# A change to a kernel

A Trainium2 kernel in raw Bass. Each change is traced through the code before it is run; then its result is given, and at the end why.

## The inputs

From the reference program:

~~~python
D_MODEL = 1024
BATCH = 1
SEQ = 128
DEPTH = 2
DEC_BATCH = 1
DEC_SEQ = 512
PAST_LEN = 128
GRID_W = 64
HEAD_DIM = 64
N_HEADS = 8
N_KV_HEADS = 2
GROUP = N_HEADS // N_KV_HEADS
ATTN_W = N_HEADS * HEAD_DIM
KV_W = N_KV_HEADS * HEAD_DIM
WINDOW = 128
BLOCK = 128
HY_W = 512
FILT_EMB = 33
FILT_BANDS = (FILT_EMB - 1) // 2
FILT_HIDDEN = 64
D_FF = 2816
CONV_W = 3
ROPE_BASE = 10000.0
LN_EPS = 1e-5
DEEPNORM_ALPHA = (2 * DEPTH) ** 0.25
DEEPNORM_BETA = (8 * DEPTH) ** -0.25
IN_COLS = ATTN_W + 2 * KV_W + 3 * HY_W + 2 * D_MODEL
SPLITS = [ATTN_W, ATTN_W + KV_W, ATTN_W + 2 * KV_W, ATTN_W + 2 * KV_W + 3 * HY_W,
          ATTN_W + 2 * KV_W + 3 * HY_W + D_MODEL]
kernel_name = 'hybrid_dit_swa_hyena_deepnorm_step'
~~~

The reference program's inputs, by name, type and shape:

~~~text
x_prompt: float32 [1, 128, 1024]
x_sample: float32 [1, 512, 1024]
cache_k: float32 [1, 2, 128, 2, 64]
cache_v: float32 [1, 2, 128, 2, 64]
c: float32 [1, 1024]
c_ctx: float32 [1024]
w_ada: float32 [2, 1024, 6144]
b_ada: float32 [2, 6144]
w_in: float32 [2, 1024, 4352]
attn_sink: float32 [2, 8]
hy_conv_w: float32 [2, 3, 1536]
hy_conv_b: float32 [2, 1536]
filt_w1: float32 [2, 33, 64]
filt_b1: float32 [2, 64]
filt_freq1: float32 [2, 64]
filt_w2: float32 [2, 64, 64]
filt_b2: float32 [2, 64]
filt_freq2: float32 [2, 64]
filt_w3: float32 [2, 64, 1024]
hy_bias: float32 [2, 512]
w_pa: float32 [2, 512, 1024]
w_pb: float32 [2, 512, 1024]
w_out: float32 [2, 1024, 1024]
ln1_g: float32 [2, 1024]
ln1_b: float32 [2, 1024]
w_up: float32 [2, 1024, 5632]
ffn_conv_w: float32 [2, 3, 2816]
ffn_conv_b: float32 [2, 2816]
w_down: float32 [2, 2816, 1024]
ln2_g: float32 [2, 1024]
ln2_b: float32 [2, 1024]
~~~

## The kernel

This version passes the check below. Parts that the changes do not touch are left out, as marked.

~~~python
import math
from contextlib import ExitStack
import numpy as np
import concourse.bass as bass
from concourse import mybir
F32 = mybir.dt.float32
F32R = mybir.dt.float32r
BF16 = mybir.dt.bfloat16
ACT = mybir.ActivationFunctionType
ALU = mybir.AluOpType
P = 128
D_MODEL, DEPTH = 1024, 2
SEQ, DEC_SEQ, PAST = 128, 512, 128
HD, NH, NKV = 64, 8, 2
HY_W, D_FF = 512, 2816
ALPHA = (2 * DEPTH) ** 0.25
LN_EPS = 1e-5
KD = D_MODEL // P
NB = (SEQ + DEC_SEQ) // P
ROW = SEQ + DEC_SEQ + 4
HALF = ROW // 2
C0, L0 = 1, SEQ + 3
CTX, LAT = slice(C0, C0 + SEQ), slice(L0, L0 + DEC_SEQ)
NFF = D_FF // P
FH = NFF // 2
NHY = HY_W // P
CHUNK = 2048
ADA_STEPS = 6 * D_MODEL // 256
ADA_FIRST = 2 * D_MODEL // 256
ADA_EARLY = 4
# ... lines 31 to 39 stand in the diff
        + [("up", FH + j) for j in range(FH)] + [("down", KD + m) for m in range(KD)])
NG = len(GEMM)
EARLY = 4
WIDTH = {"pa": EARLY * 512, "q": 2048, "k": 1024, "v": 1024, "z": 2048, "gate": 2048, "proj": 1024, "out": 2048,
# ... lines 44 to 60 left out
HALVED = [0, 1] + [at_g("gate", m) for m in range(1, EARLY + 1)] + [at_g("up", 0), at_g("up", 1)]
# ... lines 62 to 71 left out
PAR = {}
# ... lines 73 to 78 left out
FEAT = 33
NT = 2 * (SEQ + DEC_SEQ)
PAIRS = 5
# ... lines 82 to 87 left out
KV_SPACE = 3 * HY_W + 16
EVENTS = dict(
    params_in=16, trig_in=16, mod_done=6, w_hi=NG, w_split=NG, w_hi_first=len(HALVED), w_split_first=len(HALVED),
    h_hi=5 * KD, h_ready=4 * KD, hg_ready=KD, x_scaled=2 * KD,
    qkv_mm=10, qkv_out=10, rot_mm=5, rot_out=5, vt_mm=2, vt_out=4,
# ... lines 93 to 99 stand in the diff
    act_hi=22, act_ready=22, down_mm=32, down_out=32, sq_out=22, sum1_out=16, sum2_out=16,
    mean_mm=4, mean_sq=4, stat_mm=4, ln_var=4, ln_sqrt=4, ln_rstd=4, ln_mid=4 * KD, ln_norm=4 * KD,
    mod_ffn=1, pads_h=3, pads_at=1, kv_dma=32, dve_order=1, act_order=1, pool_order=1,
)
CREDIT = dict(w_split=2, down_mm=2, m_ready=1)
# ... lines 105 to 123 left out
class Counts:
# ... lines 125 to 129 left out
    def raised(self, event):
        self.n[event] = self.n.get(event, 0) + 1
        return 1
    def slot_of(self, g):
        return (self.layer * NG + g) % 2
    def due(self, event, n):
        return self.layer * EVENTS[event] + CREDIT.get(event, 0) + n
    def prev(self, event, n):
        return (self.layer - 1) * EVENTS[event] + CREDIT.get(event, 0) + n
    def now(self, event):
        return CREDIT.get(event, 0) + self.n[event]
# ... lines 141 to 143 left out
def _program(nc, A):
    st = ExitStack()
    sem = {n: st.enter_context(nc.semaphore(n)) for n in EVENTS}
# ... lines 147 to 153 stand in the diff
    def sb(name, shape, dt=F32, where=st):
        return where.enter_context(nc.sbuf_tensor(name, shape, dt))
# ... lines 156 to 160 left out
    ident = sb("ident", [P, P])
# ... lines 162 to 173 left out
    with ExitStack() as s:
        prod = sb("prod", [P, 2, HY_W], F32, s)
# ... lines 176 to 188 left out
    with ExitStack() as s:
# ... lines 190 to 203 left out
        xu = sb("xu", [P, NHY, ROW], F32, s)
# ... lines 205 to 217 left out
        with ExitStack() as s2:
            gsp = sb("g_spec", [P, 3, 2, HY_W], F32, s2)
            yhi = sb("y_hi", [P, 2, 2, HY_W], F32R, s2)
            ylo = sb("y_lo", [P, 2, 2, HY_W], F32R, s2)
            ureg = sb("u_blocks", [P, 4, HY_W], F32, s2)
            with ExitStack() as s3:
                ufold = sb("u_fold", [P, 4, HY_W], F32, s3)
            early = sb("attn_projected", [P, EARLY, ROW], F32, s2)
# ... lines 226 to 250 left out
    with ExitStack() as s:
        vhi0 = sb("filter_hi", [P, 10, HY_W], F32R, s)
        vlo0 = sb("filter_lo", [P, 10, HY_W], F32R, s)
        gst = sb("g_rows_out", [P, PAIRS, 2, HY_W], F32, s)
# ... lines 255 to 261 stand in the diff
        w2 = sb("w2", [P, P], F32, s)
        mlpv = sb("mlp_vec", [P, 4], F32, s)
        freq = sb("sine_turns_freq", [P, 2], F32, s)
    g_kept = nc.dram_tensor("g_kept", (DEPTH, P, PAIRS, 2, HY_W), F32, kind="Internal").ap()
    def mlo(d):
        return mla[:, d, :] if d < KD - 2 else mlb[:, d - KD + 2, :]
    gp = st.enter_context(nc.psum_tensor("gemm_psum", [P, 4, 512], F32))
    ax = st.enter_context(nc.psum_tensor("aux_psum", [P, 4, 512], F32))
# ... lines 270 to 273 left out
    ut_bank = lambda b: gp[:, b, :] if b < 2 else ax[:, (3, 0, 1)[b - 2], :]
    ot_bank = lambda b: gp[:, 2, :] if b + 1 < NB else ax[:, 2, :]
    spec_bank = lambda r: ax[:, r, :] if r < 2 else gp[:, r % 4, :]
    ROPE_ORDER = [4, 0, 1, 2, 3]
    mlp_bank = lambda lay, n: ax[:, 3 * lay + n, :] if 3 * lay + n < 4 else gp[:, 3 * lay + n - 2, :]
    def two(row):
        return row.rearrange("p (a b) -> p a b", a=2)
# ... lines 281 to 286 stand in the diff
    vrow = scf[:, 0:ROW]
    parc = lambda name, i: par[:, PAR[name] + i:PAR[name] + i + 1]
# ... lines 289 to 301 left out
    n_of, chunk_done = {}, []
    for kind, i in GEMM:
# ... lines 304 to 313 left out
        else:
            ev = kind + "_mm"
            n_of[ev] = n_of.get(ev, 0) + (1 if kind == "proj" and i < EARLY else 2)
            chunk_done.append((ev, n_of[ev]))
    gF = at_g("F", 0)
# ... lines 319 to 328 stand in the diff
    def early_bank(n, hf):
        where, at = EARLY_BANKS[n]
        return (gp, ax)[where][:, at + hf, 0:HALF]
# ... lines 332 to 338 stand in the diff
    GS_V = [0, 1, 6, 7, 8, 9, 2, 3, 4, 5]
    US_V = [0, 2, 3, 4, 5, 6, 7, 8, 9]
# ... lines 341 to 344 left out
    mm, tr = nc.tensor.matmul, nc.tensor.transpose
    block = st.enter_context(nc.Block())
    @block.sync
    def _(sp):
        lane = Counts(None)
        due = lane.due
        for dst, src in ((w1, "w1"), (feat, "feat"), (mlpv, "mlpv"), (w2, "w2")):
            sp.dma_start(dst[:, :], A[src]).then_inc(sem["mlp_in"], 16)
        sp.dma_start(cs[:, :, :], A["cond"]).then_inc(sem["cond_in"], 16)
        sp.dma_start(ident[:, :], A["ident"]).then_inc(sem["ident_in"], 16)
        sp.wait_ge(sem["mlp_in"], 16 * 4)
        for n, (L, what, i) in enumerate(STREAM):
# ... lines 357 to 369 left out
                    sp.wait_ge(sem["w_split"], NG * before[0] + CREDIT["w_split"] + before[2] + 1)
            if what == "pre":
                src, w = A[f"F{i}"], (F0_BLOCKS, F1_BLOCKS)[i] * P
# ... lines 373 to 387 left out
    def _(pe):
        pe.sem_inc(sem["down_mm"], CREDIT["down_mm"])
        def ada(c):
# ... lines 391 to 400 left out
            for i in range(4):
                kk = 4 * (c % 2) + i
                last = mm(gp[0:2, gi % 2, :], cs[:, kk, :], w[:, 512 * i:512 * (i + 1)],
# ... lines 404 to 412 left out
        def filter_rows(l, n0, n1):
            for n in range(n0, n1):
# ... lines 415 to 417 left out
                at = P * n if n < 2 else (2 * P if n % 2 == 0 else 2 * P + DEC_SEQ) + P * (n // 2 - 1)
                mm(ax[:, i % 4, :], h2T[:, at:at + P], w3[:, l, HY_W * (n % 2):HY_W * (n % 2 + 1)],
                   start=True, stop=True).then_inc(sem["filt_mm"], 1)
        def g_spectrum(l, pair_):
            places, s = G_V[pair_], PRE_SLOT[0 if pair_ < 3 else 1]
            at = GSP_PAIRS.index(pair_)
            pe.wait_ge(sem["gs_ready"], 10 * l + (2, 6, 6, 10, 10)[at])
            for o in range(2):
                r = 10 * l + 2 * at + o
                if r >= LATE_ROWS + 2:
                    pe.wait_ge(sem["gsp_late"], r - 1 - LATE_ROWS)
# ... lines 429 to 435 stand in the diff
                                  start=kb == 0 and n == 0, stop=kb == len(places) - 1 and n == 2)
                last.then_inc(sem["gsp_mm"], 1)
# ... lines 438 to 470 left out
        for pair_ in GSP_PAIRS[1:]:
# ... lines 472 to 474 left out
        due, raised, now, slot_of = lane.due, lane.raised, lane.now, lane.slot_of
        def tile(g, c, blocks, off, moving, event, ready=None):
# ... lines 477 to 491 left out
        def tile_half(g, c, blocks, off, moving, event, hf, ready=None):
# ... lines 493 to 501 left out
        def tile_both(g, c, blocks, off, moving, event, ready=None):
# ... lines 503 to 523 left out
                        pe.wait_ge(sem["w_split"], due("w_split", g + 1))
# ... lines 525 to 573 left out
                pe.wait_ge(sem["w_split"], due("w_split", g + 1))
# ... lines 575 to 577 left out
                        pe.wait_ge(sem["w_split"], due("w_split", g + 1))
# ... lines 579 to 581 left out
        def qk(b, n0, n1):
            for n in range(n0, n1):
                j, gr = n // 2, n % 2
# ... lines 585 to 588 left out
                at = 0
                for kd, f, m in KEYS[b]:
                    rhs = {"own": lambda: k[pr, 0, CTX], "ctx": lambda: kcT[pr, :],
                           "lat": lambda: k[pr, 0, L0 + P * f:L0 + P * (f + m)]}[kd]()
                    last = mm(ax[:, n % 4, at:at + P * m], q[pr, j, tok(b)], rhs, start=True, stop=True)
                    at += P * m
                last.then_inc(sem["qk_mm"], raised("qk_mm"))
        def p_transposed(b, n):
            pe.wait_ge(sem["exp_out"], due("exp_out", NH * b + n + 1))
            for kb in range(len(key_blocks[b])):
                last = tr(pt_bank(n)[:, P * kb:P * (kb + 1)], sc[:, n, P * kb:P * (kb + 1)], ident[:, :])
            last.then_inc(sem["pt_mm"], raised("pt_mm"))
        def pv(b, n):
# ... lines 602 to 605 left out
            for kb, (kd, i) in enumerate(key_blocks[b]):
                v = cache_v if kd == "ctx" else vtok[:, 0 if kd == "own" else 1 + i, :]
                last = mm(ax[:, 2, HD * n:HD * (n + 1)], p_t(n)[:, P * kb:P * (kb + 1)],
                          v[:, HD * (n % 2):HD * (n % 2 + 1)], start=kb == 0, stop=kb == nk - 1)
            last.then_inc(sem["pv_mm"], raised("pv_mm"))
        def to_features(b):
            pe.wait_ge(sem["osb_out"], due("osb_out", b + 1))
            for j in range(4):
                last = tr(ot_bank(b)[:, P * j:P * (j + 1)], osb[:, P * j:P * (j + 1)], ident[:, :])
# ... lines 615 to 621 stand in the diff
            for kk in range(4):
                for i, (w, a) in enumerate(((whi, ath), (whi, atl), (wlo, ath))):
                    for hf in range(2):
                        last = mm(early_bank(n, hf), w[s][:, P * (4 * n + kk):P * (4 * n + kk + 1)], a[:, kk, half(hf)],
                                  start=kk == 0 and i == 0, stop=kk == 3 and i == 2)
            last.then_inc(sem["pa_mm"], raised("pa_mm"))
        def spectrum(pair_, places):
            s = slot_of(gF if pair_ < 3 else gF1)
            nk = len(places)
            for o in range(2):
                r = 2 * pair_ + o
# ... lines 633 to 639 stand in the diff
                                  start=kb == 0 and n == 0, stop=kb == nk - 1 and n == 2)
# ... lines 641 to 654 stand in the diff
            pe.wait_ge(sem["sum1_out"], at("sum1_out", sum_i(w, KD - 2, h)))
            pe.wait_ge(sem["sum2_out"], at("sum2_out", sum_i(w, KD - 2, h)))
            ev, n = ("out_out", out_i(KD - 1, h)) if w == 0 else ("down_out", down_i(1, KD - 1, h))
            pe.wait_ge(sem[ev], at(ev, n))
            mm(ax[:, h, 0:HALF], ones[:, :], sums[:, 0, half(h)], start=True, stop=False)
            mm(ax[:, h, 0:HALF], ones[:, :], x[:, KD - 1, half(h)], start=False, stop=True)\
                .then_inc(sem["mean_mm"], raised("mean_mm"))
            pe.wait_ge(sem["sq_out"], at("sq_out", sq_i(w, KD - 1, h)))
# ... lines 663 to 665 left out
        for L in range(DEPTH):
# ... lines 667 to 669 left out
                    pe.wait_ge(sem["gsp_late"], 5 + p_)
# ... lines 671 to 681 left out
            def rotated(at):
                r = ROPE_ORDER[at]
                pe.wait_ge(sem["qkv_out"], due("qkv_out", 5 + r))
                src = q[:, r, LAT] if r < 4 else k[:, 0, LAT]
# ... lines 686 to 688 left out
            pe.wait_ge(sem["w_split"], due("w_split", 5))
# ... lines 690 to 705 left out
                pe.wait_ge(sem["w_split"], due("w_split", 6 + b))
# ... lines 707 to 736 left out
            pe.wait_ge(sem["us_ready"], due("us_ready", 1))
            pe.wait_ge(sem["ut_out"], due("ut_out", 5))
            spectrum(0, U_V[0])
            pe.wait_ge(sem["z_acc"], due("z_acc", 12))
            for p_ in range(1, 3):
                pe.wait_ge(sem["us_ready"], due("us_ready", 1 + 2 * p_))
                spectrum(p_, U_V[p_])
            pe.wait_ge(sem["w_split"], due("w_split", gA + 1))
            pe.wait_ge(sem["pads_at"], due("pads_at", 1))
            pe.wait_ge(sem["at_lo"], due("at_lo", NB))
# ... lines 747 to 778 stand in the diff
                pe.wait_ge(sem["w_split"], due("w_split", g + 2))
                if m >= EARLY:
                    tile(g + 1, 0, 4, 0, lambda kk, lo: (atl if lo else ath)[:, kk, :], "proj_mm")
                hy_in = lambda kk: pe.wait_ge(sem["hy_ready"], due("hy_ready", kk + 1))
                tile(g + 1, int(m >= EARLY), 4, 4 * P * (m >= EARLY), lambda kk, lo: (hyl if lo else hyh)[:, kk, :], "proj_mm",
# ... lines 784 to 788 left out
                pe.wait_ge(sem["w_split"], due("w_split", g + 1))
# ... lines 790 to 797 left out
                        pe.wait_ge(sem["w_split"], due("w_split", g + 1))
# ... lines 799 to 823 left out
                    pe.wait_ge(sem["w_split"], due("w_split", g + 1))
# ... lines 825 to 829 left out
                        pe.wait_ge(sem["w_split"], due("w_split", g + 1))
# ... lines 831 to 838 left out
    def _(act):
        lane = Counts("act_order")
        due, raised, now, slot_of = lane.due, lane.raised, lane.now, lane.slot_of
        run = nc.scalar.activation
# ... lines 843 to 847 left out
        for dst, src in ((mask_in, "mask"), (rot, "rot"), (ones, "ones")):
# ... lines 849 to 863 left out
                act.wait_ge(sem["gs_src"], 10 * l + n + 1)
                if l:
                    act.wait_ge(sem["gsp_mm"], GS_FREE[n])
                elif n >= 2:
                    act.wait_ge(sem["ada_mm"], 2 if n < 6 else 4)
                run(vhi0[:, GS_V[n], :], src, ACT.Copy).then_inc(sem["gs_hi"], 1)
# ... lines 870 to 872 left out
                act.wait_ge(sem["gsp_mm"], 10 * l + r + 1)
                if l and r == 0:
                    act.wait_ge(sem["g_spill"], 16 * PAIRS)
                run(gst[:, pair_, r % 2, :], gp[:, 2 + r % 2, :], ACT.Copy).then_inc(sem["gsp_out"], 1)
# ... lines 877 to 906 left out
        def split(g):
            s = slot_of(g)
            n = width(g)
            st_ = STEP[(lane.layer, "g", g)]
            act.wait_ge(sem[f"raw{st_ % 2}"], 16 * (st_ // 2 + 1))
            if g >= 2:
                ev, m = chunk_done[g - 2]
                act.wait_ge(sem[ev], due(ev, m))
            elif lane.layer:
                act.wait_ge(sem["down_mm"], due("down_mm", g - 1))
            else:
                act.wait_ge(sem["gsp_mm"], (16, 20)[g])
            run(whi[s][:, 0:n], raw[st_ % 2][:, 0:n], ACT.Copy).then_inc(sem["w_hi"], raised("w_hi"))
# ... lines 920 to 929 left out
                act.wait_ge(sem["gsp_mm"], (16, 20)[g])
            for c, event in enumerate(("w_hi_first", "w_hi")):
                run(whi[s][:, w * c:w * (c + 1)], raw[st_ % 2][:, w * c:w * (c + 1)], ACT.Copy).then_inc(sem[event], raised(event))
        def hi(dst, src, ready, n, event):
            act.wait_ge(sem[ready], due(ready, n))
            run(dst, src, ACT.Copy).then_inc(sem[event], raised(event))
# ... lines 936 to 992 left out
        for L in range(DEPTH):
# ... lines 994 to 1024 left out
                act.wait_ge(sem["g_spill"], 16 * PAIRS * DEPTH)
# ... lines 1026 to 1068 left out
                act.wait_ge(sem["ut_mm"], due("ut_mm", b + 1))
                run(ureg[:, b - 1, :] if b else uctx[:, :], ut_bank(b), ACT.Copy).then_inc(sem["ut_out"], raised("ut_out"))
            def u_hi(a, b):
                for n in range(a, b):
                    src = uctx[:, :] if n == 0 else ufold[:, n - 1, :] if n < 5 else ureg[:, n - 5, :]
# ... lines 1074 to 1085 left out
            split(gA)
            u_hi(5, 9)
# ... lines 1088 to 1113 stand in the diff
                if d >= 2:
                    act.wait_ge(sem["hg_ready"], due("hg_ready", d - 1))
                for gr, cols_ in enumerate((CTX, LAT)):
                    run(hsrc[:, d % 2, cols_], x[:, d, cols_], ACT.Identity, bias=mod[:, SH1 + d, gr:gr + 1],
                        scale=mod[:, SC1 + d, gr:gr + 1]).then_inc(sem["act_order"], raised("act_order"))
                act.wait_ge(sem["act_order"], now("act_order"))
                run(hhi[:, d, :], hsrc[:, d % 2, :], ACT.Copy).then_inc(sem["h_hi"], raised("h_hi"))
# ... lines 1121 to 1230 left out
    def _(dve):
        lane = Counts("dve_order")
        due, raised, now, slot_of = lane.due, lane.raised, lane.now, lane.slot_of
        V = nc.vector
        TT, TS, STT = V.tensor_tensor, V.tensor_scalar, V.scalar_tensor_tensor
# ... lines 1236 to 1256 left out
            dve.wait_ge(sem["gs_hi"], 10 * l + n + 1)
            TT(vlo0[:, v, :], src, f32(vhi0[:, v, :]), ALU.subtract).then_inc(sem["gs_ready"], 1)
# ... lines 1259 to 1298 left out
                    dve.wait_ge(sem["gs_src"], 10 * l + m + 1)
                elif l:
                    dve.wait_ge(sem["gs_ready"], 10)
# ... lines 1302 to 1310 left out
                    dve.wait_ge(sem["gs_ready"], 10 * l + 1)
                if m >= 2:
                    dve.wait_ge(sem["gs_ready"], 10 * l + m)
                dve.wait_ge(sem["filt_out"], 10 * l + 2 * m + 2)
                TT(ssum[:, max(m - 1, 0), :], fprod[:, 0, :], fprod[:, 1, :], ALU.add)\
                    .then_inc(sem["gs_src" if m == 0 else "filt_order"], 1)
                TT(dreg[:, m % 2, :], fprod[:, 0, :], fprod[:, 1, :], ALU.subtract).then_inc(sem["gs_src"], 1)
# ... lines 1318 to 1323 left out
            dve.wait_ge(sem["gs_src"], 10 * l + 6)
# ... lines 1325 to 1327 left out
                    dve.wait_ge(sem["gs_ready"], 10 * l + 5 + n)
                TT(fprod[:, n % 2, :], ssum[:, a, :], ssum[:, b, :], op).then_inc(sem["gs_src"], 1)
# ... lines 1330 to 1353 left out
                dve.wait_ge(sem["gsp_mm"], 10 + r + 1)
                V.tensor_copy(gst[:, GSP_PAIRS[r // 2], r % 2, :], gp[:, 2 + r % 2, :]).then_inc(sem["gsp_late"], 1)
        def split(g):
            s, n = slot_of(g), width(g)
            dve.wait_ge(sem["w_hi"], due("w_hi", g + 1))
            TT(wlo[s][:, 0:n], raw[STEP[(lane.layer, "g", g)] % 2][:, 0:n], f32(whi[s][:, 0:n]), ALU.subtract).then_inc(sem["w_split"], raised("w_split"))
# ... lines 1360 to 1366 left out
        def lo(dst, src, hi_, event_hi, n, event):
            dve.wait_ge(sem[event_hi], due(event_hi, n))
            TT(dst, src, f32(hi_), ALU.subtract).then_inc(sem[event], raised(event))
# ... lines 1370 to 1375 left out
            TT(tmp, sc_, wide(b), ALU.mult).then_inc(sem["dve_order"], raised("dve_order"))
            dve.wait_ge(sem["dve_order"], now("dve_order"))
            TT(sh, sh, tmp, ALU.add).then_inc(sem["dve_order"], raised("dve_order"))
# ... lines 1379 to 1383 left out
                        dve.wait_ge(sem["dve_order"], now("dve_order"))
                    STT(acc[:, 1:ROW - 1], z[:, a:a + ROW - 2], w(tap), acc[:, 1:ROW - 1],
                           ALU.mult, ALU.add).then_inc(sem[event if tap else "dve_order"], raised(event if tap else "dve_order"))
# ... lines 1387 to 1403 left out
            TT(row, row, trig[:, 0, :], ALU.mult).then_inc(sem["dve_order"], raised("dve_order"))
            TT(tmp, ax[:, at % 4, :], trig[:, 1, :], ALU.mult).then_inc(sem["dve_order"], raised("dve_order"))
            dve.wait_ge(sem["dve_order"], now("dve_order"))
# ... lines 1407 to 1423 left out
            STT(small[:, 8:16], small[:, 0:8], HD ** -0.5, sink, ALU.mult, ALU.max).then_inc(sem["dve_order"], raised("dve_order"))
            dve.wait_ge(sem["dve_order"], now("dve_order"))
            TS(small[:, 16:24], small[:, 8:16], -1.0, None, ALU.mult).then_inc(sem["dve_order"], raised("dve_order"))
# ... lines 1427 to 1432 left out
            TT(small[:, 48:56], small[:, 40:48], small[:, 32:40], ALU.add).then_inc(sem["dve_order"], raised("dve_order"))
            dve.wait_ge(sem["dve_order"], now("dve_order"))
            V.reciprocal(small[:, 56:64], small[:, 48:56]).then_inc(sem["dve_order"], raised("dve_order"))
# ... lines 1436 to 1458 left out
                dve.wait_ge(sem["dve_order"], now("dve_order"))
# ... lines 1460 to 1469 left out
                    .then_inc(sem[event if last else "dve_order"], raised(event if last else "dve_order"))
# ... lines 1471 to 1493 left out
                .then_inc(sem["dve_order"], raised("dve_order"))
            dve.wait_ge(sem["dve_order"], now("dve_order"))
# ... lines 1496 to 1527 left out
        for L in range(DEPTH):
# ... lines 1529 to 1561 left out
            def u_lo(a, b):
                for n in range(a, b):
                    src = uctx[:, :] if n == 0 else ufold[:, n - 1, :]
# ... lines 1565 to 1567 left out
            dve.wait_ge(sem["ut_out"], due("ut_out", 5))
            for n in range(4):
                a, b, op = ((0, 2, ALU.add), (1, 3, ALU.add), (0, 2, ALU.subtract), (1, 3, ALU.subtract))[n]
                TT(ufold[:, n, :], ureg[:, a, :], ureg[:, b, :], op).then_inc(sem["us_src"], raised("us_src"))
            dve.wait_ge(sem["us_src"], now("us_src"))
            u_lo(1, 3)
            x0_tap(1, 0)
# ... lines 1575 to 1581 stand in the diff
                dve.wait_ge(sem["usp_mm"], due("usp_mm", 2 * p_ + 1))
                TT(prod[:, 0, :], ur, gr, ALU.mult).then_inc(sem["dve_order"], raised("dve_order"))
                if p_:
                    dve.wait_ge(sem["y_ready"], due("y_ready", 2 * p_))
                TT(us[:, 0, :], ur, gi, ALU.mult).then_inc(sem["usp_out"], raised("usp_out"))
                dve.wait_ge(sem["usp_mm"], due("usp_mm", 2 * p_ + 2))
                TT(us[:, 1, :], ui, gr, ALU.mult).then_inc(sem["dve_order"], raised("dve_order"))
                TT(prod[:, 1, :], ui, gi, ALU.mult).then_inc(sem["usp_out"], raised("usp_out"))
                dve.wait_ge(sem["dve_order"], now("dve_order"))
                dve.wait_ge(sem["usp_out"], now("usp_out"))
                real = p_ < 2
                TT(us[:, 0, :], us[:, 0, :], us[:, 1, :], ALU.add).then_inc(sem["dve_order" if real else "y_src"], raised("dve_order" if real else "y_src"))
                if real:
                    dve.wait_ge(sem["dve_order"], now("dve_order"))
                    V.tensor_copy(us[0:1, 0, :], prod[0:1, 1, :]).then_inc(sem["y_src"], raised("y_src"))
                dve.wait_ge(sem["y_src"], now("y_src"))
                TT(us[:, 1, :], prod[:, 0, :], prod[:, 1, :], ALU.subtract).then_inc(sem["dve_order" if real else "y_src"], raised("dve_order" if real else "y_src"))
                if real:
                    dve.wait_ge(sem["dve_order"], now("dve_order"))
                    V.tensor_copy(us[0:1, 1, :], prod[0:1, 0, :]).then_inc(sem["y_src"], raised("y_src"))
# ... lines 1602 to 1616 stand in the diff
            for d in range(3):
# ... lines 1618 to 1625 stand in the diff
            for j in range(NHY):
                TT(xu[:, j, LAT], xu[:, j, LAT], x0c[:, j, LAT], ALU.mult).then_inc(sem["hy_src"], raised("hy_src"))
# ... lines 1628 to 1758 left out
    def _(pool):
        lane = Counts("pool_order")
        due, raised, now, slot_of = lane.due, lane.raised, lane.now, lane.slot_of
        G = nc.gpsimd
# ... lines 1763 to 1776 left out
        def h_lo(base, h, d):
            n = base + KD * h + d + 1
            pool.wait_ge(sem["h_hi"], due("h_hi", n + KD if base else n))
            G.tensor_tensor(hlo[:, d, half(h)], hsrc[:, d % 2, half(h)], f32(hhi[:, d, half(h)]), ALU.subtract)\
                .then_inc(sem["h_ready"], raised("h_ready"))
        def g_spill(l, n):
            if 10 * l + 2 * n >= LATE_ROWS:
# ... lines 1784 to 1790 stand in the diff
            pool.wait_ge(sem[ev], due(ev, n + (h is None)))
            if m > 1:
                pool.wait_ge(sem["sum1_out"], now("sum1_out"))
            G.tensor_tensor(sums[:, 0, cols_], x[:, 0, cols_] if m == 1 else sums[:, 0, cols_], x[:, m, cols_], ALU.add)\
                .then_inc(sem["sum1_out"], raised("sum1_out"))
        for L in range(DEPTH):
            lane.start(L)
            if L == 0:
                pool.dma_start(par[:, 0:NPAR], A["par"][L]).then_inc(sem["params_in"], 16)
                pool.wait_ge(sem["consts_in"], 16 * 3)
                G.tensor_copy(mask[:, :], mask_in[:, :]).then_inc(sem["mask_done"], 1)
                pool.dma_start(crow[:, :, :], A["cond_rows"]).then_inc(sem["cond_rows_in"], 16)
                pool.wait_ge(sem["mask_done"], 1)
# ... lines 1804 to 1809 stand in the diff
                    for d in range(KD):
# ... lines 1811 to 1818 stand in the diff
            zero_pads([f32(ath[:, :, :]), f32(atl[:, :, :])], "pads_at")
            pool.wait_ge(sem["vt_out"], due("vt_out", 4))
# ... lines 1821 to 1824 left out
            pool.wait_ge(sem["g_spill"], 16 * PAIRS * DEPTH)
            pool.dma_start(gsp[:, 0:2], g_kept[L, :, 0:2]).then_inc(sem["g_first_in"], 16)
# ... lines 1827 to 1882 left out
def _dft_constants():
    def forward(freqs, n_in, length):
        ang = 2 * np.pi * np.outer(np.arange(n_in), freqs) / length
        return np.cos(ang), -np.sin(ang)
# ... lines 1887 to 1893 stand in the diff
    ev, od = forward(2 * kk, SEQ, NC), forward(2 * kk + 1, SEQ, NC)
    ny = np.cos(np.pi * np.arange(SEQ))
    evi = ev[1].copy()
    evi[:, 0] = ny
    ctx = [np.hstack([ev[0], zero]), np.hstack([zero, od[0]]), np.hstack([evi, zero]), np.hstack([zero, od[1]])]
    br, bi = back(np.concatenate([2 * kk, 2 * kk + 1]), SEQ, NC)
    br[0] /= 2
# ... lines 1901 to 1927 stand in the diff
    out["ones"] = np.ones((P, P), np.float32)
# ... lines 1929 to 1943 left out
    def times(L):
# ... lines 1945 to 1951 left out
        back = (L - np.arange(L)) % L
        wback = window[back].copy()
        wback[0] = 0.0
# ... lines 1955 to 1964 stand in the diff
    out = {}
    D = DEPTH
# ... lines 1967 to 1981 left out
    pa = np.asarray(i["w_pa"]).reshape(D, NH, HD, D_MODEL)[:, heads].reshape(D, 512, D_MODEL)
# ... lines 1983 to 1990 left out
    first = w_ada[0, :, :2 * D_MODEL].reshape(2, 4, P, 4, 512)
# ... lines 1992 to 2020 left out
def kernel(**inputs):
# ... lines 2022 to 2025 left out
    A = {n: nc.dram_tensor("in_" + n, a.shape, mybir.dt.from_np(a.dtype), kind="ExternalInput").ap()
# ... lines 2027 to 2029 left out
    for n, s in outs.items():
        A[n] = nc.dram_tensor("res_" + n, s, F32, kind="ExternalOutput").ap()
# ... lines 2032 to 2036 left out
~~~

## The check

Each version is built for the chip and then run in the instruction-level simulator with its race detector on. The run must end, and the outputs must be finite and agree with the reference within bounds. A version can fail by a data race, a semaphore race, a deadlock, NaN or inf, wrong values, a read of memory that it has not written, or a refusal by the build. The simulator fills memory that was never written with NaN and refuses most reads of bytes that still belong to an earlier tile.

## Change 1, to the kernel above

~~~diff
--- before.py
+++ after.py
@@ -31,9 +31,9 @@
 ADA_ROWS = 6
 ADA_GROUP = D_MODEL // 256
 DOWN_W = FH * P
-F0_BLOCKS, F1_BLOCKS = 14, 16
+F0_BLOCKS, F1_BLOCKS = 12, 10
 GEMM = ([("q", 0), ("q", 1), ("k", 0), ("v", 0)] + [("z", i) for i in range(6)]
-        + [("F", 0), ("pa", 0), ("I", 0), ("F", 1), ("I", 1)]
+        + [("F", 0), ("pa", 0), ("F", 1), ("I", 0)]
         + [x for m in range(KD) for x in (("gate", m), ("proj", m))]
         + [("out", i) for i in range(4)]
         + [("up", j) for j in range(FH)] + [("down", m) for m in range(KD)]
@@ -93,7 +93,7 @@
     z_mm=12, z_raw=12, z_acc=12, z_out=12, xu_ready=4,
     qk_mm=40, qk_out=40, soft_m=5, exp_out=40,
     pt_mm=40, pt_act=20, pt_dve=20, pv_mm=40, osb_out=5, ot_mm=5, at_hi=5, at_lo=5,
-    ut_mm=5, ut_out=5, us_src=4, us_hi=9, us_ready=5, us_rest=4, usp_mm=10, usp_out=10,
+    ut_mm=5, ut_out=5, us_src=4, us_hi=9, us_ready=5, us_rest=4, usp_mm=10, usp_out=10, odd_out=2,
     y_src=10, y_hi=10, y_ready=10, cinv_mm=1, cinv_out=1, linv_mm=4, hy_src=4, hy_hi=4, hy_ready=4,
     gate_mm=16, gate_out=16, pa_mm=EARLY, pa_out=EARLY, proj_mm=16 - EARLY, proj_out=16 - EARLY, m_src=8, m_hi=8, m_ready=8,
     out_mm=16, out_out=16, up_mm=48, up_raw=24, up_acc=24, up_taps=22, up_gelu=22, up_out=22,
@@ -147,7 +147,7 @@
     for n in ("raw0", "raw1", "ada_mm", "row_first", "col_mm", "ada_t",
               "cond_rows_in", "cond_rows", "gsp_late", "b_next_in", "cond_in", "x_in", "mlp_in", "consts_in", "x_zero",
               "w3_in", "w3_next_in", "ada_in0", "ada_in1", "ada_in2", "ada_in3", "win_first_in", "win_rest_in", "pre_hi", "pre_split", "filt_mm", "filt_out", "filt_order",
-              "gs_src", "gs_hi", "gs_ready", "gsp_mm", "gsp_out", "g_spill", "g_first_in", "g_mid_in", "g_odd_in", "g_last_in",
+              "gs_src", "g_halves", "gs_hi", "gs_ready", "gsp_mm", "gsp_out", "g_spill", "g_first_in", "g_mid_in", "g_odd_in", "g_last_in",
               "cond_ready", "mod_next", "aff_ffn", "aff_next", "x_norm", "ident_in", "mlp_mm", "mlp_arg", "mlp_sin", "mlp_order", "mask_done",
               "y_dma"):
         sem[n] = st.enter_context(nc.semaphore(n))
@@ -255,7 +255,9 @@
         rows0 = sb("mod_rows_first", [P, 2 * D_MODEL], F32, s)
         h1T = sb("h1T", [P, NT], F32, s)
         h2T = sb("h2T", [P, NT], F32, s)
-        feat = sb("feat", [FEAT, NT], F32, s)
+        with ExitStack() as s2:
+            feat = sb("feat", [FEAT, NT], F32, s2)
+        g_first = sb("g_first_half", [P, 2, HY_W], F32, s)
         dreg = sb("d_block", [P, 2, HY_W], F32, s)
         ada_out = sb("ada_products", [P, D_MODEL], F32, s)
         w1 = sb("w1", [FEAT, P], F32, s)
@@ -281,6 +283,9 @@
     def tok(b):
         at = C0 if b == 0 else L0 + P * (b - 1)
         return slice(at, at + P)
+    def u_cols(b):
+        at = L0 + 2 * P * ((b - 1) // 2) + (b - 1) % 2
+        return CTX if b == 0 else slice(at, at + 2 * P - 1, 2)
     f32 = lambda ap: ap.bitcast(F32)
     AG1, AG2 = small[:, 64:64 + 2 * KD], small[:, 64 + 2 * KD:64 + 4 * KD]
     scf = sc[:, :, :].rearrange("p a b -> p (a b)")
@@ -319,10 +324,10 @@
     STREAM = stream()
     STEP = {item: n for n, item in enumerate(STREAM)}
     gA = gF + 1
-    gI, gF1, gI1, gG = gA + 1, gA + 2, gA + 3, gA + 4
-    chunk_done[gF:gG] = [("cinv_mm", 1), ("pa_mm", EARLY), ("linv_mm", 2), ("usp_mm", 10), ("linv_mm", 4)]
+    gF1, gI, gG = gA + 1, gA + 2, gA + 3
+    chunk_done[gF:gG] = [("usp_mm", 6), ("pa_mm", EARLY), ("usp_mm", 10), ("linv_mm", 4)]
     G_SLOT = [0, 1, 2, 0, 1]
-    EARLY_BANKS = [(1, 2), (1, 0), (1, 0), (0, 2)]
+    EARLY_BANKS = [(1, 2), (1, 0), (1, 2), (1, 0)]
     FIRST_AT = {3: 0, 2: 1, 0: 2}
     def v_part(pl, lo):
         return v_first[:, FIRST_AT[pl], int(lo), :] if pl in FIRST_AT else (vlo if lo else vhi)[:, pl, :]
@@ -332,7 +337,7 @@
     def early_pair(n):
         where, at = EARLY_BANKS[n]
         return (gp, ax)[where][:, at:at + 2, 0:HALF]
-    G_V = [(0, 1), (2, 3), (4, 5), (6, 7, 8, 9), (6, 7, 8, 9)]
+    G_V = [(0, 1), (2, 3), (4, 5), (6, 8), (7, 9)]
     U_V = [(0, 0)] + G_V[1:]
     GSP_PAIRS = [0, 3, 4, 1, 2]
     Y_SLOT = [0, 1, 0, 1, 0]
@@ -429,7 +434,7 @@
                 elif r >= 2:
                     pe.wait_ge(sem["gsp_out"], r - 1)
                 for kb, pl in enumerate(places):
-                    blk = (4 * pair_ + 2 * o + kb) if pair_ < 3 else (8 * (pair_ - 3) + 4 * o + kb)
+                    blk = 4 * (pair_ % 3) + 2 * o + kb
                     cols_ = slice(P * blk, P * (blk + 1))
                     for n, (w, v) in enumerate(((whi, vhi0), (whi, vlo0), (wlo, vhi0))):
                         last = mm(gp[:, 2 + r % 2, :], w[s][:, cols_], v[:, pl, :],
@@ -615,7 +620,7 @@
             last.then_inc(sem["ot_mm"], raised("ot_mm"))
         def u_transposed(b):
             for j in range(NHY):
-                last = tr(ut_bank(b)[:, P * j:P * (j + 1)], xu[:, j, tok(b)], ident[:, :])
+                last = tr(ut_bank(b)[:, P * j:P * (j + 1)], xu[:, j, u_cols(b)], ident[:, :])
             last.then_inc(sem["ut_mm"], raised("ut_mm"))
         def attn_projected(n):
             s = slot_of(gA)
@@ -633,7 +638,7 @@
                 if r >= 6:
                     pe.wait_ge(sem["usp_out"], due("usp_out", r - 3))
                 for kb, pl in enumerate(places):
-                    blk = (4 * pair_ + 2 * o + kb) if pair_ < 3 else (8 * (pair_ - 3) + 4 * o + kb)
+                    blk = 4 * (pair_ % 3) + 2 * o + kb
                     cols_ = slice(P * blk, P * (blk + 1))
                     for n, (w, lo) in enumerate(((whi, False), (whi, True), (wlo, False))):
                         last = mm(spec_bank(r), w[s][:, cols_], v_part(pl, lo),
@@ -641,14 +646,19 @@
                 last.then_inc(sem["usp_mm"], raised("usp_mm"))
         def inverse(pair_, slot, first, final):
             ys = Y_SLOT[pair_]
+            parts = lambda ap: ap if pair_ < 3 else ap.rearrange("p (a t) -> p a t", a=2)
+            def out(j):
+                if pair_ < 3:
+                    return ax[:, j, 256 * (pair_ - 1):256 * pair_]
+                return ax[:, j, :].rearrange("p (a b t) -> p a b t", a=2, b=2)[:, :, pair_ - 3, :]
             for o in (1, 0):
                 pe.wait_ge(sem["y_ready"], due("y_ready", 2 * pair_ + 2 - o))
                 for j in (3, 0, 1, 2):
                     if first and o and j == 2:
                         pe.wait_ge(sem["cinv_out"], due("cinv_out", 1))
-                    at = 512 * (2 * ((pair_ - 1) % 2) + o)
+                    at = 256 * (2 * (pair_ - 1) + o)
                     for n, (y, w) in enumerate(((yhi, whi), (yhi, wlo), (ylo, whi))):
-                        last = mm(ax[:, j, :], y[:, ys, o, P * j:P * (j + 1)], w[slot][:, at:at + 512],
+                        last = mm(out(j), y[:, ys, o, P * j:P * (j + 1)], parts(w[slot][:, at:at + 256]),
                                   start=first and o == 1 and n == 0, stop=final and o == 0 and n == 2)
             last.then_inc(sem["linv_mm"], raised("linv_mm"))
         def ln_stats(w, h, at):
@@ -747,32 +757,27 @@
             attn_projected(0)
             pe.wait_ge(sem["usp_out"], due("usp_out", 2))
             attn_projected(1)
+            for n in (2, 3):
+                pe.wait_ge(sem["pa_out"], due("pa_out", n - 1))
+                attn_projected(n)
+            pe.wait_ge(sem["w_split"], due("w_split", gF1 + 1))
             pe.wait_ge(sem["y_ready"], due("y_ready", 2))
-            pe.wait_ge(sem["pa_out"], due("pa_out", 1))
-            s = slot_of(gF)
+            pe.wait_ge(sem["pa_out"], due("pa_out", 3))
+            s = slot_of(gF1)
             for j in range(NHY):
                 for o in range(2):
-                    cols_ = slice(P * (12 + o), P * (13 + o))
+                    cols_ = slice(P * (8 + o), P * (9 + o))
                     for n, (y, w) in enumerate(((yhi, whi), (yhi, wlo), (ylo, whi))):
                         last = mm(ax[:, 2, P * j:P * (j + 1)], y[:, 0, o, P * j:P * (j + 1)], w[s][:, cols_],
                                   start=o == 0 and n == 0, stop=o == 1 and n == 2)
             last.then_inc(sem["cinv_mm"], raised("cinv_mm"))
-            pe.wait_ge(sem["pa_out"], due("pa_out", 2))
-            attn_projected(2)
-            pe.wait_ge(sem["usp_out"], due("usp_out", 4))
-            attn_projected(3)
+            pe.wait_ge(sem["us_rest"], due("us_rest", 4))
+            spectrum(3, U_V[3])
+            spectrum(4, U_V[4])
             pe.wait_ge(sem["w_split"], due("w_split", gI + 1))
-            pe.wait_ge(sem["pa_out"], due("pa_out", 3))
-            inverse(1, slot_of(gI), True, False)
-            pe.wait_ge(sem["w_split"], due("w_split", gF1 + 1))
-            pe.wait_ge(sem["us_rest"], due("us_rest", 4))
             pe.wait_ge(sem["pa_out"], due("pa_out", 4))
-            spectrum(3, U_V[3])
-            inverse(2, slot_of(gI), False, False)
-            spectrum(4, U_V[4])
-            pe.wait_ge(sem["w_split"], due("w_split", gI1 + 1))
-            inverse(3, slot_of(gI1), False, False)
-            inverse(4, slot_of(gI1), False, True)
+            for pair_ in range(1, PAIRS):
+                inverse(pair_, slot_of(gI), pair_ == 1, pair_ == PAIRS - 1)
             for m in range(KD):
                 g = at_g("gate", m)
                 h_gemm(g, 2, "gate_mm", m == 0)
@@ -1088,26 +1093,28 @@
             def early_row(n):
                 act.wait_ge(sem["pa_mm"], due("pa_mm", n + 1))
                 run(two(early[:, n, :]), early_pair(n), ACT.Copy).then_inc(sem["pa_out"], raised("pa_out"))
+            act.wait_ge(sem["usp_mm"], due("usp_mm", 4))
+            split(gF1)
             for p_ in range(PAIRS):
-                if p_ == 0:
-                    act.wait_ge(sem["usp_mm"], due("usp_mm", 4))
                 for o in range(2):
                     if p_ == 2:
                         act.wait_ge(sem["cinv_mm"], due("cinv_mm", 1))
                     if p_ >= 3:
                         act.wait_ge(sem["linv_mm"], due("linv_mm", p_ - 2))
-                    hi(yhi[:, Y_SLOT[p_], 1 - o, :], us[:, o, :], "y_src", 2 * p_ + o + 1, "y_hi")
+                    src = us[:, o, :] if p_ < 3 else (us, prod)[o][:, p_ - 3, :]
+                    hi(yhi[:, Y_SLOT[p_], 1 - o, :], src, "y_src", 2 * p_ + o + 1, "y_hi")
                 if p_ == 0:
                     early_row(0)
                     early_row(1)
-                    split(gI)
                 if p_ == 1:
                     early_row(2)
                     early_row(3)
-                    split(gF1)
-                if p_ == 3:
-                    split(gI1)
-            split(gG)
+                    split(gI)
+                if p_ == 2:
+                    for o in range(2):
+                        act.wait_ge(sem["usp_mm"], due("usp_mm", 7 + o))
+                        run(ureg[:, 2 * o, :], spec_bank(6 + o), ACT.Copy).then_inc(sem["odd_out"], raised("odd_out"))
+                    split(gG)
             act.wait_ge(sem["usp_mm"], due("usp_mm", 10))
             act.wait_ge(sem["pads_h"], due("pads_h", 2))
             for d in range(KD):
@@ -1575,7 +1582,7 @@
             u_lo(3, 5)
             x0_tap(1, 2)
             split(gA)
-            for p_ in range(PAIRS):
+            for p_ in range(3):
                 gr, gi = gsp[:, G_SLOT[p_], 0, :], gsp[:, G_SLOT[p_], 1, :]
                 ur, ui = spec_bank(2 * p_), spec_bank(2 * p_ + 1)
                 dve.wait_ge(sem[("g_first_in", "g_first_in", "g_mid_in", "g_odd_in", "g_last_in")[p_]], 16 * (L + 1))
@@ -1602,15 +1609,41 @@
                 for o in range(2):
                     ys = Y_SLOT[p_]
                     lo(ylo[:, ys, 1 - o, :], us[:, o, :], yhi[:, ys, 1 - o, :], "y_hi", 2 * p_ + o + 1, "y_ready")
-                if p_ == 1:
-                    split(gI)
-                    dve.wait_ge(sem["cinv_mm"], due("cinv_mm", 1))
-                    for j in range(NHY):
-                        STT(xu[:, j, CTX], xu[:, j, CTX], parc("hy_bias", j), ax[:, 2, P * j:P * (j + 1)],
-                               ALU.mult, ALU.add).then_inc(sem["cinv_out" if j == 3 else "dve_order"], raised("cinv_out" if j == 3 else "dve_order"))
+                if p_ == 0:
                     split(gF1)
-                if p_ == 3:
-                    split(gI1)
+            split(gI)
+            dve.wait_ge(sem["cinv_mm"], due("cinv_mm", 1))
+            for j in range(NHY):
+                STT(xu[:, j, CTX], xu[:, j, CTX], parc("hy_bias", j), ax[:, 2, P * j:P * (j + 1)],
+                       ALU.mult, ALU.add).then_inc(sem["cinv_out" if j == 3 else "dve_order"], raised("cinv_out" if j == 3 else "dve_order"))
+            for o in range(2):
+                dve.wait_ge(sem["odd_out"], due("odd_out", o + 1))
+                dve.wait_ge(sem["usp_mm"], due("usp_mm", 9 + o))
+                first = ureg[:, 2 * o, :]
+                TT(ureg[:, 2 * o + 1, :], first, spec_bank(8 + o), ALU.subtract).then_inc(sem["usp_out"], raised("usp_out"))
+                dve.wait_ge(sem["usp_out"], now("usp_out"))
+                TT(first, first, spec_bank(8 + o), ALU.add).then_inc(sem["usp_out"], raised("usp_out"))
+            dve.wait_ge(sem["usp_out"], now("usp_out"))
+            dve.wait_ge(sem["y_ready"], due("y_ready", 6))
+            for at in range(2):
+                gr, gi = gsp[:, at, 0, :], gsp[:, at, 1, :]
+                ur, ui = ureg[:, at, :], ureg[:, 2 + at, :]
+                dve.wait_ge(sem[("g_odd_in", "g_last_in")[at]], 16 * (L + 1))
+                if at:
+                    dve.wait_ge(sem["dve_order"], now("dve_order"))
+                for to, a, b in ((prod[:, 0, :], ur, gr), (prod[:, 1, :], ui, gi), (us[:, 0, :], ur, gi), (us[:, 1, :], ui, gr)):
+                    TT(to, a, b, ALU.mult).then_inc(sem["dve_order"], raised("dve_order"))
+                dve.wait_ge(sem["dve_order"], now("dve_order"))
+                TT(ur, prod[:, 0, :], prod[:, 1, :], ALU.subtract).then_inc(sem["dve_order"], raised("dve_order"))
+                TT(ui, us[:, 0, :], us[:, 1, :], ALU.add).then_inc(sem["dve_order"], raised("dve_order"))
+            dve.wait_ge(sem["dve_order"], now("dve_order"))
+            for at, op in ((0, ALU.add), (1, ALU.subtract)):
+                for to, n in ((us, 2), (prod, 0)):
+                    TT(to[:, at, :], ureg[:, n, :], ureg[:, n + 1, :], op).then_inc(sem["y_src"], raised("y_src"))
+            for p_ in (3, 4):
+                for o in range(2):
+                    lo(ylo[:, Y_SLOT[p_], 1 - o, :], (us, prod)[o][:, p_ - 3, :], yhi[:, Y_SLOT[p_], 1 - o, :],
+                       "y_hi", 2 * p_ + o + 1, "y_ready")
             split(gG)
             dve.wait_ge(sem["cinv_out"], now("cinv_out"))
             TT(xu[:, :, CTX], xu[:, :, CTX], x0c[:, :, CTX], ALU.mult).then_inc(sem["dve_order"], raised("dve_order"))
@@ -1618,8 +1651,14 @@
                 h_lo_row(d)
             dve.wait_ge(sem["linv_mm"], due("linv_mm", 4))
             for j in range(NHY):
-                STT(xu[:, j, LAT], xu[:, j, LAT], parc("hy_bias", j), ax[:, j, :], ALU.mult, ALU.add)\
-                    .then_inc(sem["dve_order"], raised("dve_order"))
+                rows = xu[:, j, LAT].rearrange("p (a t b) -> p a b t", a=2, b=2)
+                same, turned = (ax[:, j, 256 * a:256 * (a + 1)].rearrange("p (b t) -> p b t", b=2) for a in range(2))
+                for a in range(2):
+                    STT(rows[:, a], rows[:, a], parc("hy_bias", j), same, ALU.mult, ALU.add)\
+                        .then_inc(sem["dve_order"], raised("dve_order"))
+                dve.wait_ge(sem["dve_order"], now("dve_order"))
+                for a, op in ((0, ALU.add), (1, ALU.subtract)):
+                    TT(rows[:, a], rows[:, a], turned, op).then_inc(sem["dve_order"], raised("dve_order"))
                 if j:
                     h_lo_row(2 + j)
             dve.wait_ge(sem["dve_order"], now("dve_order"))
@@ -1784,7 +1823,19 @@
                 pool.wait_ge(sem["gsp_late"], 10 * l + 2 * n + 2 - LATE_ROWS)
             else:
                 pool.wait_ge(sem["gsp_out"], 10 * l + 2 * n + 2)
-            pool.dma_start(g_kept[l, :, GSP_PAIRS[n]], gst[:, GSP_PAIRS[n]]).then_inc(sem["g_spill"], 16)
+            pool.dma_start(g_kept[l, :, GSP_PAIRS[n]], g_first[:, :] if n == 1 else gst[:, GSP_PAIRS[n]]).then_inc(sem["g_spill"], 16)
+        def g_combine(l):
+            if l:
+                pool.wait_ge(sem["g_spill"], 16 * PAIRS)
+            if l:
+                pool.wait_ge(sem["gsp_late"], 2)
+            pool.wait_ge(sem["gsp_out"], 10 * l + (4 if l else 6))
+            for o in range(2):
+                G.tensor_tensor(g_first[:, o, :], gst[:, 3, o, :], gst[:, 4, o, :], ALU.add).then_inc(sem["g_halves"], 1)
+            pool.wait_ge(sem["g_halves"], 4 * l + 2)
+            for o in range(2):
+                G.tensor_tensor(gst[:, 4, o, :], gst[:, 3, o, :], gst[:, 4, o, :], ALU.subtract).then_inc(sem["g_halves"], 1)
+            pool.wait_ge(sem["g_halves"], 4 * l + 4)
         def sum1(w, m, h=None):
             cols_ = slice(0, ROW) if h is None else half(h)
             ev, n = ("out_out", out_i(m, h or 0)) if w == 0 else ("down_out", down_i(1, m, h or 0))
@@ -1804,6 +1855,8 @@
                 pool.wait_ge(sem["mlp_arg"], 6)
                 zero_pads([hsrc], "pads_h")
                 for n in range(PAIRS):
+                    if n == 1:
+                        g_combine(0)
                     g_spill(0, n)
                 g_spill(1, 0)
                 for h in range(2):
@@ -1811,8 +1864,11 @@
                         if h == 0 and d == 3:
                             pool.wait_ge(sem["gs_ready"], 20)
                         h_lo(0, h, d)
-                        for n in {3: (1,), 5: (2,), 7: (3, 4)}.get(d, ()) if h == 0 else ():
-                            g_spill(1, n)
+                        if d == KD - 1:
+                            if h:
+                                g_combine(1)
+                            for n in (1, 2) if h else (3, 4):
+                                g_spill(1, n)
             pool.wait_ge(sem["h_ready"], due("h_ready", 2 * KD))
             pool.dma_start(trig[:, :, :], A["trig"]).then_inc(sem["trig_in"], 16)
             pool.wait_ge(sem["qkv_out"], due("qkv_out", 8))
@@ -1887,7 +1943,7 @@
     def back(freqs, n_out, length):
         ang = 2 * np.pi * np.outer(freqs, np.arange(n_out)) / length
         return 2 * np.cos(ang) / length, -2 * np.sin(ang) / length
-    f0, i0, i1 = [], [], []
+    i0, f1 = [], []
     N, NC = 2 * DEC_SEQ, 2 * SEQ
     kk = np.arange(SEQ // 2)
     zero = np.zeros((SEQ, SEQ // 2))
@@ -1901,27 +1957,29 @@
     bi[0] = np.cos(np.pi * np.arange(SEQ)) / NC
     cinv = [br, bi]
     k4 = np.arange(P)
+    two = [2 * np.arange(P) + b for b in range(2)]
     lat = []
     for add in (0, 2):
         re, im = forward(4 * k4 + add, DEC_SEQ // 2, N)
+        br, bi = back(4 * k4 + add, DEC_SEQ // 2, N)
         if add == 0:
             im = im.copy()
             im[:, 0] = np.cos(np.pi * np.arange(DEC_SEQ // 2))
-        lat += [re[:P], re[P:], im[:P], im[P:]]
-        br, bi = back(4 * k4 + add, DEC_SEQ, N)
-        if add == 0:
             br[0] /= 2
-            bi[0] = np.cos(np.pi * np.arange(DEC_SEQ)) / N
-        i0 += [br, bi]
-    f0 = ctx + lat + cinv
-    f1 = []
-    for o in range(2):
-        fr = 2 * (P * o + np.arange(P)) + 1
-        re, im = forward(fr, DEC_SEQ, N)
-        f1 += [m[P * b:P * (b + 1)] for m in (re, im) for b in range(4)]
-        i1 += list(back(fr, DEC_SEQ, N))
+            bi[0] = np.cos(np.pi * np.arange(DEC_SEQ // 2)) / N
+        lat += [m[rows] for m in (re, im) for rows in two]
+        i0 += [m[:, cols] for m in (br, bi) for cols in two]
+    f0 = ctx + lat
+    re, im = forward(4 * k4 + 1, DEC_SEQ, N)
+    br, bi = back(4 * k4 + 1, DEC_SEQ, N)
+    for rows in two:
+        f1 += [m[rows + add] for m in (re, im) for add in (0, DEC_SEQ // 2)]
+        for m in (br, bi):
+            a, b = m[:, rows], m[:, rows + DEC_SEQ // 2]
+            i0 += [(a + b) / 2, (a - b) / 2]
+    f1 += cinv
     cat = lambda xs: np.ascontiguousarray(np.hstack(xs).astype(np.float32))
-    return {"F0": cat(f0), "F1": cat(f1), "I0": cat(i0), "I1": cat(i1)}
+    return {"F0": cat(f0), "F1": cat(f1), "I0": cat(i0)}
 def _shape_constants():
     out = _dft_constants()
     out["ident"] = np.eye(P, dtype=np.float32)
@@ -1955,10 +2013,12 @@
         return feats, feats[back], window, wback
     fc, fcb, wc, wcb = times(SEQ)
     fl, flb, wl, wlb = times(DEC_SEQ)
-    out["feat"] = np.ascontiguousarray(np.concatenate([fc, fcb, fl, flb]).T)
+    at = [DEC_SEQ // 2 * a + 2 * np.arange(P) + b for a in range(2) for b in range(2)]
+    turned = np.concatenate(at)
+    out["feat"] = np.ascontiguousarray(np.concatenate([fc, fcb, fl[turned], flb[turned]]).T)
     blocks = [wc, wcb]
-    for b in range(4):
-        blocks += [wl[P * b:P * (b + 1)], wlb[P * b:P * (b + 1)]]
+    for rows in at:
+        blocks += [wl[rows], wlb[rows]]
     out["window"] = np.ascontiguousarray(np.stack(blocks, axis=1))
     return out
 def _layouts(i):
~~~

### Trace

1. The diff, hunk by hunk.
   - Constants: `F0_BLOCKS, F1_BLOCKS = 12, 10`. GEMM drops `("I", 1)` and puts F1 before I0.
   - EVENTS gains `odd_out=2`; the semaphore list gains `g_halves`.
   - `feat` moves into a nested stack. `g_first` takes its bytes, and later tiles move down.
   - `u_cols`, `chunk_done`, `EARLY_BANKS` and `G_V` change.
   - PE: `blk`, the transposes, `inverse`, and the order of cinv, spectra and inverses.
   - ACT: splits reordered, spec 6 and 7 copied to `ureg`.
   - DVE: the pair loop is cut to three, with a new odd section and a new output stage.
   - Pool: `g_combine`, and layer 1 spills moved.
   - Host: DFT tables, `feat` and `window` order.

2. Chunk indices. q, q, k, v are 0–3 and z is 4–9, so gF=10, gA=11, gF1=12, gI=13, gG=14. The assignment to `chunk_done[gF:gG]` replaces four entries with four. Split 12 waits usp_mm 6, the last read of F0 now that cinv reads F1. Split 13 waits pa_mm 4, split 14 waits usp_mm 10, and chunk 15 waits linv_mm 4. Each is the last reader of its slot. By the printed list NG goes from 73 to 72; `slot_of` uses `layer * NG + g`, so the slot two chunks back is still the one reused.

3. Are the table widths and block indices consistent? F0 is ctx 4 plus lat 8, giving 12. F1 is 8 plus cinv 2, giving 10. `blk = 4 * (pair_ % 3) + 2 * o + kb` gives pair 3 blocks 0–3, pair 4 blocks 4–7, and cinv 8 and 9. I0 has 16 blocks, 2048 columns; `at = 256 * (2 * (pair_ - 1) + o)` runs from 0 to 1792. All fit.

4. Is the arithmetic right? Blocks 1–4 are now even and odd times of the first half, then of the second. `u_cols(1)` starts at L0 with step 2 and stop at+255, which is 128 elements; `u_cols(4)` starts at L0+257 and ends at L0+511. Folding (0,2) and (1,3) still pairs t with t+256. Pair 3 reads places 6 and 8 (even t), pair 4 reads 7 and 9 (odd t).
   With f=4k+1, X(f)=E+O and X(f+512)=E−O, and these cover all odd frequencies through conjugates. `g_combine` makes the same sum and difference for the filter. Even times need Y1+Y2 and odd times Y1−Y2, which the `y_src` loop forms. I0 stores (a+b)/2 and (a−b)/2, and the output stage recovers a and b. Pair 1 repeats after 256 and pair 2 changes sign, matching `same` and `turned`. `feat` and `window` use the same `at` order.

5. PSUM written bits in `inverse`. Pair 1 starts the bank on columns 0–255; `start=` is true only there. Pair 2 meets clear bits on columns 256–511 and overwrites, as the Trainium skill's PSUM page states. Pairs 3 and 4 add to columns already written. No second start clears partial sums.

6. PSUM banks. attn 0 uses ax2,3; attn 1 uses ax0,1 after usp_out 2; attn 2 waits pa_out 1, attn 3 waits pa_out 2. cinv in ax2 waits pa_out 3. The inverses wait pa_out 4 and, for j=2, cinv_out. Spectra 6–9 sit in gp2,3,0,1 and wait usp_out 3–6, the last reads of rows 2–5. ACT reads gp2,3 while PE writes gp0,1. The later gates' gp reuse is ordered through inverse 3, which needs y_ready 7, after usp_out 10.

7. Can the new order deadlock here? ACT at split(gF1) needs usp_mm 6; PE reaches that without any y. DVE p0 gives y_src 2, ACT gives y_hi 2 and early rows 0 and 1, and DVE then splits gF1. PE proceeds through attn 2 and 3. ACT p1 gives early rows 2 and 3, then split(gI) on pa_mm 4. PE cinv needs w_split 13 and pa_out 3, both reached. ACT p2 waits cinv_mm, then copies usp_mm 7 and 8; after cinv PE needs us_rest 4 and usp_out 3–6. Split(gG) waits usp_mm 10. DVE splits gI, serves cinv, then does the odd section. ACT p3 waits linv_mm 1, which needs y_ready 4 and cinv_out. No cycle appears.

8. Counters. usp_out is 6 plus 2×2, giving 10. y_src is 6 plus 4: 7 is `us[:,0]`, 8 `prod[:,0]`, 9 `us[:,1]`, 10 `prod[:,1]`. ACT reads `(us, prod)[o][:, p_ - 3, :]` at `2 * p_ + o + 1`, the same order. odd_out is 2.

9. Reuse of `ureg`. ACT overwrites blocks 0 and 2 after usp_mm 7 and 8, which follow `pe.wait_ge(sem["us_rest"], ...)`; by name that covers the low parts of blocks 5–8, whose producer is left out. ACT's own `u_hi(5, 9)` is earlier. In the DVE section each read after write and each write after read has a wait, including `usp_out` between subtract and in-place add, and `dve_order` before round 1 overwrites `prod` and `us`. Before it, `y_ready` 6 covers the reads of `us`.

10. yhi slot 1 for pair 3 follows linv_mm 1, and slot 0 for pair 4 follows linv_mm 2. ylo follows through y_hi. gsp slots 0 and 1 wait g_odd_in and g_last_in; the loads' own waits are left out, but the usp_out counts for pairs 0–2 are unchanged.

11. `g_combine`. In layer 0, gsp_out 6 covers pairs 0, 3 and 4. Four `g_halves` increments are awaited in twos before the in-place subtract and before the DMA. In layer 1, the formula `10 * l + 2 * n + 2 - LATE_ROWS` and `5 + p_` suggest LATE_ROWS=14, so gsp_out 14 covers rows 10–13 and gsp_late 2 covers pair 4. `g_spill` 80 protects g_first and gst from the earlier DMAs. GpSimd reads only SBUF.

12. Space and lifetime of g_first. feat took 5120 bytes and g_first takes 4096, so dreg starts inside feat's last 1024 bytes. dreg is first written after filt_out 2, which follows PE's filter matmuls and thus the MLP; the exact MLP loop is left out. What the layer tiles place over g_first is left out too. `h_lo` runs before g_combine(1) now, so an overlap of hlo with g_first would be harmful; no printed line shows one.

13. The spills 1 and 2 now follow `h_lo(0, 1, 7)`, which needs h_hi 16. ACT's `act.wait_ge(sem["g_spill"], 16 * PAIRS * DEPTH)` would close a cycle if it came before the second half of h_hi; its place is left out. Pool's own wait on 160 comes after all spills.

14. Output stage. `rows[:, a]` is a [p, b, t] view with a two-element step; `same` is one PSUM input, so the one-PSUM-input rule holds. A `dve_order` wait separates the STT from the TT, and the following wait precedes the multiply by x0c.

15. Weighing. Every printed count, bank and identity closes. The riskiest new access is g_first with its late spill; `pool.wait_ge(sem["g_halves"], 4 * l + 4)` closes the visible part, while tile overlap and the place of ACT's spill wait stay unseen. If it fails, a race over the overlaid bytes or a deadlock at the late spill is likeliest. The forecast is a pass.

Verdict before the run: it passes the check (chance of passing: 69 in 100).

### Result

The version passed the check. It also gave the right result on a Trainium2 chip.

## Why change 1 passed

A near version was refused by the build:

~~~text
AssertionError: scalar_tensor_tensor: in0 lowers to [[2576, 128], [256, 2], [1, 2], [2, 128]], which has 3 free dimensions of more than one element; the compiler back end takes at most two besides the partition dimension (contiguous dimensions merge: slice or rearrange the operand so that they do, or issue one scalar_tensor_tensor per outer index) (the compiler back end: "ScalarTensorTensor instruction requires 2D or 3D inputs")
  line 2091, in kernel: _program(nc, A)
  line 1237, in _program: @block.vector
  line 1656, in _: STT(rows, rows, parc("hy_bias", j), same.unsqueeze(1).to_broadcast([P, 2, 2, P]), ALU.mult, ALU.add)\
~~~

From that version to this one:

~~~diff
--- before.py
+++ after.py
@@ -778,5 +778,5 @@
             pe.wait_ge(sem["pa_out"], due("pa_out", 4))
             for pair_ in range(1, PAIRS):
-                inverse(pair_, slot_of(gI), pair_ < 3, pair_ > 2)
+                inverse(pair_, slot_of(gI), pair_ == 1, pair_ == PAIRS - 1)
             for m in range(KD):
                 g = at_g("gate", m)
@@ -1654,6 +1654,7 @@
                 rows = xu[:, j, LAT].rearrange("p (a t b) -> p a b t", a=2, b=2)
                 same, turned = (ax[:, j, 256 * a:256 * (a + 1)].rearrange("p (b t) -> p b t", b=2) for a in range(2))
-                STT(rows, rows, parc("hy_bias", j), same.unsqueeze(1).to_broadcast([P, 2, 2, P]), ALU.mult, ALU.add)\
-                    .then_inc(sem["dve_order"], raised("dve_order"))
+                for a in range(2):
+                    STT(rows[:, a], rows[:, a], parc("hy_bias", j), same, ALU.mult, ALU.add)\
+                        .then_inc(sem["dve_order"], raised("dve_order"))
                 dve.wait_ge(sem["dve_order"], now("dve_order"))
                 for a, op in ((0, ALU.add), (1, ALU.subtract)):
~~~

The most fragile place that a run shows is the new output stage on the Vector engine. `rows` views a latent row of `xu` as (a, b, t). The message prints that view as `[[2576, 128], [256, 2], [1, 2], [2, 128]]`: after the partition dimension, free steps 256, 1 and 2, with counts 2, 2 and 128. Steps 1 and 2 interleave even and odd times, so no neighbouring dimensions merge.

The near version passed all of `rows` to one `STT`, with `same` broadcast over a. The builder refused it: `scalar_tensor_tensor` may have at most two free dimensions of more than one element besides the partition. That rule comes from the message.

This version keeps it with `for a in range(2):` and `STT(rows[:, a], rows[:, a], parc("hy_bias", j), same, ALU.mult, ALU.add)`. Slicing a away leaves [1, 2] and [2, 128], exactly two. `same` needs no broadcast, since each half adds the same 256 columns. The following `TT(rows[:, a], rows[:, a], turned, op)` uses the same slices, and the `dve_order` wait between them orders the in-place read. The simulator and the chip run agree on the result.

The other line that differs, in `inverse`, is not what the message reports. With `pair_ < 3` the start of pair 2 would clear the written bits of pair 1 in the same bank, and pairs 3 and 4 would then overwrite pair 1's columns instead of adding to them. The refusal came at build, so no run shows that fault; step 5 checked it for this version.

The trace in hindsight. The forecast was right. Step 14 reached the deciding line but closed it on the single PSUM input and the ordering wait. It saw `rows[:, a]` as a [p, b, t] view without asking how many free dimensions `scalar_tensor_tensor` accepts; the count is two of two, so the conclusion holds with no margin noted. Step 15 called `g_first` and its late spill riskiest, a different place from the one the near run exposes.

Steps 9, 10, 12 and 13 rested partly on left-out lines, and step 11 inferred LATE_ROWS=14. The pass settles for this run the doubts left open: no race over the bytes of `g_first` and no deadlock at the late spill.

To carry over. When a change rearranges an operand of `scalar_tensor_tensor` into interleaved blocks, count its free dimensions of more than one element after merging contiguous ones: the builder takes at most two besides the partition dimension.
